# A change to a kernel

A Trainium2 kernel in raw Bass. Each change is traced through the code before it is run; then its result is given, and at the end why.

## The inputs

From the reference program:

~~~python
D_MODEL = 1024
BATCH = 1
SEQ = 1024
DEPTH = 1
HEAD_DIM = 64
N_SB_HEADS = 8
N_FOX_HEADS = 8
D_SB = N_SB_HEADS * HEAD_DIM
D_FOX = N_FOX_HEADS * HEAD_DIM
D_MIX = D_SB + D_FOX
D_IN = 3 * D_SB + 3 * D_FOX + D_MIX + N_FOX_HEADS
Q_BLOCK = 128
EPS = 1e-6
kernel_name = "hybrid_stickbreaking_fox_adaln"
_drawn_inputs = setup_inputs
def setup_inputs(seed: int = 0) -> dict:
    key = jax.random.key(seed)
    ks = jax.random.split(key, 12)
    x = jax.random.normal(ks[0], (BATCH, SEQ, D_MODEL), jnp.float32)
    c = jax.random.normal(ks[1], (BATCH, D_MODEL), jnp.float32)
    w_ada = jax.random.normal(ks[2], (DEPTH, D_MODEL, 3 * D_MODEL), jnp.float32) * (0.1 * D_MODEL ** -0.5)
    b_ada = jax.random.normal(ks[3], (DEPTH, 3 * D_MODEL), jnp.float32) * 0.02
    g_norm = 1.0 + 0.02 * jax.random.normal(ks[4], (DEPTH, D_MODEL), jnp.float32)
    w_in = jax.random.normal(ks[5], (DEPTH, D_MODEL, D_IN), jnp.float32) * (D_MODEL ** -0.5)
    b_f = (jnp.linspace(1.0, 6.0, N_FOX_HEADS, dtype=jnp.float32)[None, :]
           + 0.1 * jax.random.normal(ks[6], (DEPTH, N_FOX_HEADS), jnp.float32))
    g_grp = 1.0 + 0.02 * jax.random.normal(ks[7], (DEPTH, D_MIX), jnp.float32)
    w_out = jax.random.normal(ks[8], (DEPTH, D_MIX, D_MODEL), jnp.float32) * (D_MIX ** -0.5)
    g_final = 1.0 + 0.02 * jax.random.normal(ks[9], (D_MODEL,), jnp.float32)
    return {"x": x, "c": c, "w_ada": w_ada, "b_ada": b_ada, "g_norm": g_norm,
            "w_in": w_in, "b_f": b_f, "g_grp": g_grp, "w_out": w_out, "g_final": g_final}
def setup_inputs(seed=0):
    import zlib
    import numpy as np
    out = dict(_drawn_inputs(seed))
    spreads = {}
    factors = {'g_norm': 3.303, 'g_grp': 5.587, 'g_final': 2.848}
    for name, (base, spread) in spreads.items():
        noise = np.random.default_rng([zlib.crc32(name.encode()), seed]).standard_normal(out[name].shape)
        drawn = base * np.exp(spread * noise) if base else spread * noise
        out[name] = __import__('jax').numpy.asarray(drawn.astype(out[name].dtype))
    for name, factor in factors.items():
        out[name] = (out[name] * factor).astype(out[name].dtype)
    return out
~~~

## The kernel

This version passes the check below. Parts that the changes do not touch are left out, as marked.

~~~python
from contextlib import ExitStack
import numpy as np
import concourse.bass as bass
from concourse import mybir
def hybrid_trunk_kernel(nc, x, x_t, c, w_ada_t, const_cols, w_blocks, w_f, w_out, g_final, identity, out):
    fp32 = mybir.dt.float32
    fp32r = mybir.dt.float32r
    bf16 = mybir.dt.bfloat16
    ALU = mybir.AluOpType
    ACT = mybir.ActivationFunctionType
    P = 128
    SEQ, D = x.shape
    HD = 64
    DC = D // P
# ... lines 15 to 24 left out
    SCALE = HD ** -0.5
# ... lines 26 to 39 left out
    for p in range(PAIRS):
        if p + 1 < PAIRS:
            blocks += [(p + 1, "q"), (p + 1, "k"), (p, "g"), (p + 1, "v")]
        else:
            blocks += [(p, "g")]
    N_FIRST = 4
    F_LO = 32
    F_LATER = 64
    units = [(0, "q", 0), (0, "k", 0), (0, "v", 0), (0, "v", 1), (-1, "f", 0), (-1, "f", 1), (0, "k", 1), (0, "q", 1)]
    units += [(p, kind, h) for p, kind in blocks[N_FIRST:] for h in range(NHALF)]
    block_no = {b: i for i, b in enumerate(blocks)}
    unit_no = {u: i for i, u in enumerate(units)}
    k_units = [i for i, u in enumerate(units) if u[1] == "k"]
    def w_block(p, kind):
        t, j = p % 2, p // 2
        group = 6 + t if kind == "g" else 3 * t + "qkv".index(kind)
        return w_blocks[group * (N_TYPE // P) + j]
    first_pieces = [(th, d) for th in range(NHALF) for d in range(DC)]
    all_units = list(range(UNITS))
    S_PIECE = numbered([(g, j) for g in all_units for j in range(len(pieces(g)))])
    SB_PIECE = numbered([(g, j) for g in all_units if is_sb(g) for j in range(len(pieces(g)))])
    FX_PIECE = numbered([(g, j) for g in all_units if not is_sb(g) for j in range(len(pieces(g)))])
    SB_UNIT = numbered([g for g in all_units if is_sb(g)])
    FX_UNIT = numbered([g for g in all_units if not is_sb(g)])
    piece_list = list(S_PIECE)
# ... lines 65 to 71 stand in the diff
        p, i = g // STEPS, g % STEPS
        if g < UNITS and i == V_STEPS[0] and p + 1 < PAIRS:
            t_items.append(("V", p + 1, 0))
        if g < UNITS and i == V_STEPS[1]:
            t_items.append(("V", p, 1))
        if g < UNITS and (p, i) == (PAIRS - 1, SUMS_AT):
            t_items += [("SS", p - 2, 0), ("SS", p - 1, 0)]
        if g == UNITS:
            t_items.append(("SS", p - 1, 0))
        if g < UNITS:
            t_items += [("T", g, j) for j in range(len(tgroups(g)))]
        if g == 0:
            t_items.append(("V", 0, 0))
    T_ITEM = numbered(t_items)
    T_HI = numbered([e for e in t_items if e[0] != "SS"])
    LO_UNITS = numbered([u for u in units if u[1] != "v"])
    LAST = PAIRS - 1
    Y_SPLIT = numbered([LAST - 1, LAST])
    jobs = [("w", h, m) for h in range(NHALF) for m in range(DC)]
    jobs += [("y", h, m) for m in range(LAST - 2) for h in range(NHALF)]
    job_steps = [(p, i) for p in (1, 3) for i in (1, 2, 5, 6, 8, 9, 10, 12)]
    job_steps += [(LAST - 2, i) for i in (1, 2, 4, 5, 6, 8, 9, 10, 11, 12)]
    JOB_AT = dict(zip(job_steps, range(len(jobs))))
    JOBS_BY = {p: sum(q <= p for q, _ in job_steps) for p in range(-1, PAIRS)}
    QUARTERS = 4
# ... lines 97 to 111 left out
    with ctx:
        def sb(name, shape, dt=fp32):
# ... lines 114 to 147 left out
        work = sb("work", [P, 9, SEQ])
        U = [work[:, 0, :], work[:, 1, :]]
        R = [work[:, 2, :], work[:, 3, :]]
        CUM = [work[:, 4, :], work[:, 5, :]]
        VT = work[:, 6, :]
        O_T = work[:, 7, :]
        G_T = work[:, 8, :]
        sq_sum = sb("sq_sum", [P, 2, SEQ])
        spare = sb("spare", [P, 2, HALF])
        gate_half = spare[:, 0, :]
        o_shift = spare[:, 1, :].rearrange("p (s n) -> p s n", s=2)
        ident = sb("ident", [P, P])
        ident_bf = sb("ident_bf", [P, P], bf16)
        mask_f = sb("mask_f", [P, 2, P])
        mask_bf = sb("mask_bf", [P, 2, P], bf16)
        ones_square = sb("ones", [P, P])
        ones = ones_square[:, 0:1]
        small = sb("small", [P, 200])
        ada = small[:, 0:24]
        b_ada_sb = small[:, 24:48]
        g_norm_sb = small[:, 48:56]
        g_grp_sb = small[:, 56:64]
        a_cols = small[:, 176:184]
        root_first = small[:, 184:185]
        ss_x = small[:, 72:80]
        shift = small[:, 192:200]
        rms_v = small[:, 80:96]
        rms_s = small[:, 96:112]
        rms_y = small[:, 112:128]
        rms_t = small[:, 128:144]
        ss_o = small[:, 144:160]
        b_f_sb = small[0:8, 64:65]
        row_max = small[:, 164:168]
# ... lines 181 to 187 stand in the diff
        SCORE = [psum[:, 2, :], psum[:, 3, :], psum[:, 4, :]]
        TRANS = [psum[:, 5, :], psum[:, 6, :]]
        OUT = psum[:, 7, :]
        s_const = sem("s_const")
        s_x = [sem(f"s_x{i}") for i in range(TB)]
        s_ssx = sem("s_ssx")
        s_xt = sem("s_xt")
        s_diag = sem("s_diag")
        s_rdown = sem("s_rdown")
        s_rall = sem("s_rall")
        s_xscaled = sem("s_xscaled")
        s_xchunk = [sem(f"s_xchunk{i}") for i in range(4)]
        s_xna = sem("s_xna")
        s_xnd = sem("s_xnd")
        s_hfull = sem("s_hfull")
        s_wa = [sem(f"s_wa{i}") for i in range(9)]
        s_c = sem("s_c")
        s_call = sem("s_call")
        s_csig = sem("s_csig")
        s_cact = sem("s_cact")
        s_ada = sem("s_ada")
        s_b1 = sem("s_b1")
        s_acol = sem("s_acol")
        s_rv = sem("s_rv")
        s_rs = sem("s_rs")
# ... lines 213 to 227 left out
        s_plo = sem("s_plo")
        s_f = sem("s_f")
        s_fa = sem("s_fa")
# ... lines 231 to 311 left out
        Z = [G_T, R[0], R[1], VT, CUM[0], G_T, R[0], R[1]]
        RES = Z[STORED:] + [U[1], O_T, U[0]]
        SQUARES = U[0]
        def gate_of(p):
            return GATE_LAST if p == LAST else G_T
        ADA_SLOTS = [VT, O_T, G_T, ada_early[:, 0, :], ada_early[:, 1, :], ada_early[:, 2, :], CUM[1]]
# ... lines 318 to 331 left out
        def _(sp):
            sp.dma_start(CUM[0][0:1, :], c[0:1, :]).then_inc(s_c, 16)
# ... lines 334 to 336 left out
            def load_ada(n):
# ... lines 338 to 340 left out
                if before is not None:
                    sp.wait_ge(s_ada, before + 1)
# ... lines 343 to 428 left out
            for g in range(UNITS):
# ... lines 430 to 433 left out
                if p == 0 and GATE_FROM <= i < GATE_FROM + DC - LATE_SLOTS:
                    load_ada(2 * DC + LATE_SLOTS + i - GATE_FROM)
                if p == 0 and i == GATE_FROM + DC:
                    store_gate()
                if (p, i) in JOB_AT:
                    if len(pending) == 2:
                        store_job(pending.pop(0))
                    load_job(JOB_AT[p, i])
                    pending.append(JOB_AT[p, i])
                elif pending:
                    store_job(pending.pop(0))
                if (p, i) in QUARTER_AT:
                    quarter(QUARTER_AT[p, i])
                if p == LAST:
                    if i == 0:
                        quarter(QUARTERS)
                    if i in X_AT:
                        for n in X_AT[i]:
                            load_x_again(n)
                    for n in SB_AT.get(i - 1, ()):
                        t, h = sb_units[n]
                        k = sb_tiles.index(t)
                        if h == 1 and k < STORED:
                            store_z(k)
                            load_x_again(k + 5)
# ... lines 459 to 469 stand in the diff
                        sp.dma_start(CUM[a], c_dram[p + a:p + a + 1, :].partition_broadcast(P)).then_inc(s_cumb, 16)
            def load_z(n):
                sp.wait_ge(s_zst[n], 16)
                sp.dma_start(RES[sb_tiles[n]], sb_dram[n]).then_inc(s_zld[n], 16)
            sp.wait_ge(s_logit, FX_PIECE[UNITS - 1, 1])
            sp.dma_start(CUM[1], g_final[0:1, :].partition_broadcast(P)).then_inc(s_row, 16)
            sp.wait_ge(s_t, T_ITEM["T", UNITS - 1, 1])
            load_z(0)
            sp.wait_ge(s_sq, squares_added(LAST))
            sp.wait_ge(s_y, PAIRS)
            load_z(1)
            sp.wait_ge(s_t, T_ITEM["SS", LAST, 0])
            load_z(2)
            sp.wait_ge(s_done, TB)
            sp.dma_start(out_tiles[TB - 1][:, 0:HALF], RES[TB - 1][:, 0:HALF]).then_inc(s_store[TB - 1], 16)
            for t in range(TB):
                sp.wait_ge(s_store[t], 16 if t < TB - 1 else 32)
        @block.gpsimd
        def _(pool):
            nc.gpsimd.memset(mask_f[:], 0.0).then_inc(s_mask, 1)
            for part in w_parts(N_FIRST - 1):
                nc.gpsimd.memset(part.bitcast(fp32), 0.0).then_inc(s_fzero, 1)
            pool.wait_ge(s_mask, 1)
            nc.gpsimd.affine_select(out=mask_f[:, 0, :], in_=mask_f[:, 0, :], compare_op=ALU.is_gt, fill=MASKED,
                                    base=0, pattern=[[-1, P]], channel_multiplier=1).then_inc(s_mask, 1)
            nc.gpsimd.affine_select(out=mask_f[:, 1, :], in_=mask_f[:, 1, :], compare_op=ALU.is_ge, fill=MASKED,
                                    base=0, pattern=[[-1, P]], channel_multiplier=1).then_inc(s_mask, 1)
            def split_w(b):
# ... lines 498 to 504 left out
                nc.gpsimd.tensor_scalar(hi, w_raw[:], 1.0, 1.0, ALU.mult, ALU.mult).then_inc(s_whi, 1)
                pool.wait_ge(s_whi, b + 1)
                nc.gpsimd.tensor_tensor(lo, w_raw[:], hi.bitcast(fp32), ALU.subtract).then_inc(s_wlo, 1)
            def do_job(n):
# ... lines 509 to 512 left out
                if kind == "w":
                    pool.wait_ge(s_grow, 16 * (half + 1))
                    nc.gpsimd.tensor_tensor(piece, piece, gate_half, ALU.mult).then_inc(s_jsc, 1)
                    pool.wait_ge(s_jsc, n + 1)
                nc.gpsimd.tensor_scalar(hi.bitcast(fp32r), piece, 1.0, 1.0, ALU.mult, ALU.mult).then_inc(s_jhi, 1)
                pool.wait_ge(s_jhi, n + 1)
                nc.gpsimd.tensor_tensor(piece.bitcast(fp32r), piece, hi, ALU.subtract).then_inc(s_jlo, 1)
            def split_quarter(k):
# ... lines 521 to 523 left out
                nc.gpsimd.tensor_scalar(hi.bitcast(fp32r), piece, 1.0, 1.0, ALU.mult, ALU.mult).then_inc(s_qhi, 1)
                pool.wait_ge(s_qhi, k + 1)
                nc.gpsimd.tensor_tensor(piece.bitcast(fp32r), piece, hi, ALU.subtract).then_inc(s_qlo, 1)
# ... lines 527 to 532 left out
                if m % 2 == 0:
                    flat = stacks[:, 0, :, :, :].rearrange("p h s n -> p (h s) n")
                    pool.dma_start(flat[:, m:m + 2, :], y_split_dram[m]).then_inc(s_ypl[m], 16)
                elif m < 4:
                    hi, lo = y_parts(m)
                    pool.dma_start(lo, y_split_dram[m, :, 0, :]).then_inc(s_ypl[m], 16)
                    pool.dma_start(hi, y_split_dram[m, :, 1, :]).then_inc(s_ypl[m], 16)
                else:
                    pool.dma_start(stacks[:, 1, 0, 0:2, :], y_split_dram[m]).then_inc(s_ypl[m], 16)
            def load_wo(kind, half):
                rows = slice(kind * DC // 2, (kind + 1) * DC // 2)
                cols = slice(half * HALF, (half + 1) * HALF)
                pool.dma_start(h_lo[:, rows, cols], w_split_dram[half, 0, :, rows, :]).then_inc(s_wol[2 * kind + half], 16)
                pool.dma_start(h_hi[:, rows, cols], w_split_dram[half, 1, :, rows, :]).then_inc(s_wol[2 * kind + half], 16)
            def sb_probs(g):
                n = (g % TB + 1) * P
                pool.wait_ge(s_scan, SB_UNIT[g])
                nc.gpsimd.tensor_tensor(U[g % 2][:, 0:n - 1], U[g % 2][:, 0:n - 1], R[g % 2][:, 1:n],
                                        ALU.mult).then_inc(s_prob, 1)
            def fx_probs(g):
                n = (g % TB + 1) * P
                pool.wait_ge(s_inv, FX_UNIT[g])
                nc.gpsimd.tensor_scalar(U[g % 2][:, 0:n], U[g % 2][:, 0:n], row_inv[:, g % 2:g % 2 + 1], 1.0,
                                        ALU.mult, ALU.mult).then_inc(s_prob, 1)
            def gate_pair(p):
# ... lines 558 to 563 stand in the diff
            split_w(N_FIRST)
            sb_probs(0)
            sb_probs(1)
            for g in range(UNITS):
                p, i = g // STEPS, g % STEPS
                if g + 1 < UNITS and not is_sb(g + 1):
# ... lines 570 to 575 stand in the diff
                    add_squares(p - 1)
# ... lines 577 to 582 stand in the diff
                if before in QUARTER_AT:
                    split_quarter(QUARTER_AT[before])
                if (p, i) == (LAST - 1, STEPS - 2):
                    pool.wait_ge(s_score, S_PIECE[LAST * STEPS - 1, 1])
                    load_y_parts(0)
                if (p, i) == (LAST - 1, STEPS - 1):
                    load_y_parts(2)
                    load_y_parts(4)
                if p == LAST:
                    if i == 1:
                        pool.wait_ge(s_score, S_PIECE[g + 1, 0])
                        load_wo(0, 0)
                    if i == 3:
                        pool.wait_ge(s_score, S_PIECE[g + 1, 0])
                        load_wo(0, 1)
                    if i == 6:
                        pool.wait_ge(s_proj, len(units))
                        load_y_parts(1)
                    if i == 7:
                        load_y_parts(3)
                    if i == 8:
                        load_wo(1, 0)
                    if i == 10:
                        load_wo(1, 1)
                    if i == 12:
# ... lines 608 to 611 left out
            nc.gpsimd.tensor_tensor(SQUARES, O_T, O_T, ALU.mult).then_inc(s_sq, 1)
        @block.scalar
        def _(act):
            act.dma_start(ident[:], identity).then_inc(s_id, 16)
            act.dma_start(small[:, 24:65], const_cols).then_inc(s_const, 16)
            act.dma_start(w_f_raw[:], w_f).then_inc(s_wearly[2], 16)
            act.wait_ge(s_call, 1)
            nc.scalar.activation(CUM[1].rearrange("p (a n) -> p a n", a=2), psum[:, 0:2, :], ACT.Sigmoid).then_inc(s_csig, 1)
# ... lines 620 to 631 left out
            def scale_rows(part):
                cols = X_PARTS[part]
                act.wait_ge(s_rn, 5)
                for t in range(2):
                    last = nc.scalar.activation(x_row(t)[:, cols], x_row(t)[:, cols], ACT.Copy, scale=rms_y[:, t:t + 1])
                last.then_inc(s_xna, 1)
            def spread_diagonal():
                act.wait_ge(s_rn, 10)
                for t in range(4, TB):
                    last = nc.scalar.activation(root_diag[:, (t - 4) * P:(t - 3) * P], ident[:], ACT.Copy,
                                                scale=rms_y[:, t:t + 1])
# ... lines 643 to 657 left out
            def norm_columns(d):
                act.wait_ge(s_b1, 1)
                act.wait_ge(s_ada, 2 * d + 2)
                nc.scalar.activation(shift[:, d:d + 1], ada[:, d:d + 1], ACT.Identity, bias=b_ada_sb[:, d:d + 1])
                nc.scalar.activation(a_cols[:, d:d + 1], ada[:, DC + d:DC + d + 1], ACT.Identity,
                                     bias=b_ada_sb[:, DC + d:DC + d + 1],
                                     scale=g_norm_sb[:, d:d + 1]).then_inc(s_acol, 1)
            def h_piece(n):
                th, d = first_pieces[n]
                if th:
                    act.wait_ge(s_xscaled, d + 1)
                    nc.scalar.activation(h_hi[:, d, HALF:SEQ], spare[:, n % 2, :], ACT.Identity,
                                         bias=shift[:, d:d + 1]).then_inc(s_hhi, 1)
# ... lines 671 to 673 left out
                nc.scalar.activation(h_hi[:, d, 0:HALF], X_BANK, ACT.Identity, bias=shift[:, d:d + 1],
                                     scale=a_cols[:, d:d + 1]).then_inc(s_hhi, 1)
                if n >= 2:
                    act.wait_ge(s_hlo, n - 1)
                nc.scalar.activation(spare[:, n % 2, :], X_BANK, ACT.Identity, bias=shift[:, d:d + 1],
                                     scale=a_cols[:, d:d + 1]).then_inc(s_hfull, 1)
            def proj_out(u, first=True, second=True):
                p, kind, th = units[u]
                bank = PROJ[proj_bank(u)]
                st = p % 2
                cols = slice(th * HALF, (th + 1) * HALF)
                if first:
                    act.wait_ge(s_proj, u + 1)
                if kind == "k":
                    for a in range(2):
                        src = bank[a * HD:(a + 1) * HD, :]
                        if a == 0 and first or a == 1 and second:
                            nc.scalar.activation(stacks[0:HD, st, a, 1, cols], src, ACT.Copy)
                            nc.scalar.activation(stacks[HD:P, st, a, 1, cols], src,
                                                 ACT.Copy).then_inc(s_phi if a else s_phk, 1)
                    return
                if not first:
                    return
                if kind == "q":
                    nc.scalar.activation(stacks[0:HD, st, 0, 0, cols], bank[0:HD, :], ACT.Copy, scale=SCALE)
                    nc.scalar.activation(stacks[0:HD, st, 1, 0, cols], bank[HD:P, :], ACT.Copy,
                                         scale=SCALE).then_inc(s_phi, 1)
                elif kind == "v":
                    if p >= 4:
                        act.wait_ge(s_sq, squares_added(p - 2))
                    nc.scalar.activation(VT[:, cols], bank, ACT.Copy).then_inc(s_phi, 1)
                elif kind == "g":
                    if p == LAST:
                        act.wait_ge(s_wlo, len(blocks))
# ... lines 708 to 714 stand in the diff
                    nc.scalar.activation(CUM[1][0:8, cols], bank[at:at + 8, :], ACT.Copy).then_inc(s_phi, 1)
            def scores_out(g):
                for j, (a, e) in enumerate(pieces(g)):
                    if is_sb(g):
                        if j == 0 and g % STEPS < 2 and JOBS_BY[g // STEPS - 1] > 0:
                            n = JOBS_BY[g // STEPS - 1]
                            act.wait_ge(s_jst[g % 2], 16 * len(range(g % 2, n, 2)))
                        if j == 0 and g >= 2:
                            act.wait_ge(s_t, T_ITEM["T", g - 2, len(tgroups(g - 2)) - 1])
                        act.wait_ge(s_score, S_PIECE[g, j])
                        bank = SCORE[(S_PIECE[g, j] - 1) % 3][:, 0:e - a]
                        nc.scalar.activation(U[g % 2][:, a:e], bank, ACT.Sigmoid)
                        nc.scalar.activation(R[g % 2][:, a:e], bank, ACT.Sigmoid, scale=-1.0).then_inc(s_sig, 1)
                if not is_sb(g):
                    n = (g % TB + 1) * P
                    act.wait_ge(s_max, FX_UNIT[g])
                    nc.scalar.activation(U[g % 2][:, 0:n], U[g % 2][:, 0:n], ACT.Exp, bias=neg_max[:, g % 2:g % 2 + 1],
                                         accum_out=row_sum[:, g % 2:g % 2 + 1]).then_inc(s_exp, 1)
            def values_out(q):
                a = (q // (TB // 2)) % 2
                act.wait_ge(s_pv, q + 1)
                if q >= 2:
                    act.wait_ge(s_pvd, q - 1)
                nc.scalar.activation(o_shift[a * HD:(a + 1) * HD, q % 2, :], OUT[HD:P, 0:2 * P],
                                     ACT.Copy).then_inc(s_pvs, 1)
# ... lines 740 to 742 left out
            def vt_out(p, j):
                n = T_ITEM["V", p, j]
                act.wait_ge(s_t, n)
                if (p, j) == (1, 0):
                    act.wait_ge(s_ada, 3 * DC)
# ... lines 748 to 764 left out
            def last_squares():
                assert D == 2 ** (2 * (D.bit_length() // 2))
                t = TB - 1
                for half, done, sums in ((0, s_finh, ss_x[:, t:t + 1]), (1, s_fin, ss_last)):
                    act.wait_ge(done, 1 if half == 0 else TB)
                    place = (t % 2) * D + half * HALF
                    nc.scalar.activation(pt_hi[:].rearrange("p a n -> p (a n)")[:, place:place + HALF],
                                         RES[t][:, half * HALF:(half + 1) * HALF], ACT.Square, scale=D ** -0.5,
# ... lines 773 to 790 left out
            split_first_w(0)
            scale_rows(0)
            split_first_w(1)
            h_piece(0)
            split_first_w(2)
            split_first_w(3)
            scale_rows(1)
            for n in range(1, 2 * DC):
                h_piece(n)
                if n == 6:
                    spread_diagonal()
                if n + 1 < DC:
                    norm_columns(n + 1)
                if n == 1:
                    scale_rows(2)
                if 2 <= n <= 5:
                    row_squares(n + 2)
                if n == 5:
                    x_roots(1)
                if n == DC - 1:
                    roots_down()
                if n == DC:
                    proj_out(0)
                if n == DC + 1:
                    proj_out(1, second=False)
                if n == DC + 2:
# ... lines 817 to 828 stand in the diff
            for u in range(N_FIRST - 1, 2 * N_FIRST - 2):
                proj_out(u)
            for g in range(UNITS):
                p, i = g // STEPS, g % STEPS
                u = 2 * N_FIRST + 8 * p + i // 2
                if p == LAST and i == SUMS_AT + 1:
                    act.wait_ge(s_rv, 3)
                    nc.scalar.activation(rms_s[:, 0:TB], rms_v[:, 0:TB], ACT.Sqrt).then_inc(s_rs, 1)
                if i == V_STEPS[0] and p + 1 < PAIRS:
                    vt_out(p + 1, 0)
                if i == V_STEPS[1]:
                    vt_out(p, 1)
                    if p >= 1:
                        square_pair(p - 1)
# ... lines 843 to 850 stand in the diff
                if g == 0:
                    for first_u in range(2 * N_FIRST - 2, 2 * N_FIRST):
                        proj_out(first_u)
                    vt_out(0, 0)
                if i % 2 == 1 and u < len(units):
                    proj_out(u, second=False)
                if i % 2 == 0 and 2 * N_FIRST < u < len(units) + 1:
# ... lines 858 to 863 stand in the diff
            act.wait_ge(s_pv, GROUPS)
            for t in range(TB):
                if t < TB - 1:
                    final_square(t)
                else:
                    last_squares()
                if t >= 1:
                    store(t - 1)
            act.wait_ge(s_done, TB + 1)
            act.dma_start(out_tiles[TB - 1][:, HALF:], RES[TB - 1][:, HALF:]).then_inc(s_store[TB - 1], 16)
        @block.vector
        def _(dve):
            refined = [0]
            def inverse_root(y, v, s, t, number):
                steps = refined[0]
                dve.wait_ge(s_rs, number)
                nc.vector.reciprocal(y, s).then_inc(s_rn, 1)
                dve.wait_ge(s_rn, steps + 1)
                nc.vector.tensor_tensor(t, y, y, ALU.mult).then_inc(s_rn, 1)
                dve.wait_ge(s_rn, steps + 2)
                nc.vector.tensor_tensor(t, t, v, ALU.mult).then_inc(s_rn, 1)
                dve.wait_ge(s_rn, steps + 3)
                nc.vector.tensor_scalar(t, t, -0.5, 1.5, ALU.mult, ALU.add).then_inc(s_rn, 1)
                dve.wait_ge(s_rn, steps + 4)
                nc.vector.tensor_tensor(y, y, t, ALU.mult).then_inc(s_rn, 1)
                dve.wait_ge(s_rn, steps + 5)
                refined[0] += 5
            def mean_square(v, ss, n):
                nc.vector.tensor_scalar(v, ss, 1.0 / n, EPS, ALU.mult, ALU.add).then_inc(s_rv, 1)
# ... lines 893 to 898 left out
            def scale_rows(part):
                cols = X_PARTS[part]
                for t in range(2, 4):
                    last = nc.vector.tensor_scalar(x_row(t)[:, cols], x_row(t)[:, cols], rms_y[:, t:t + 1], None,
                                                   ALU.mult)
# ... lines 904 to 911 left out
            nc.vector.tensor_tensor(CUM[0].rearrange("p (a n) -> p a n", a=2), psum[:, 0:2, :],
                                    CUM[1].rearrange("p (a n) -> p a n", a=2), ALU.mult).then_inc(s_cact, 1)
            dve.wait_ge(s_cact, 1)
            def ada_column(n):
# ... lines 916 to 918 left out
                nc.vector.tensor_tensor_reduce(out=stage, in0=stage, in1=CUM[0], scale=1.0, scalar=0.0,
                                               op0=ALU.mult, op1=ALU.add,
                                               accum_out=ada[:, col:col + 1]).then_inc(s_ada, 1)
            dve.wait_ge(s_const, 16)
            nc.vector.scalar_tensor_tensor(out=b_ada_sb[:, DC:2 * DC], in0=b_ada_sb[:, DC:2 * DC], scalar=1.0,
                                           in1=g_norm_sb, op0=ALU.add, op1=ALU.mult).then_inc(s_b1, 1)
            def split_first_w(b):
                hi, lo = w_parts(b)
                dve.wait_ge(s_whi, b + 1)
                if blocks[b][1] == "f":
                    nc.vector.tensor_tensor(lo[:, :, F_LATER + F_LO:F_LATER + F_LO + 8], raw_of(b),
                                            hi[:, :, 0:8].bitcast(fp32), ALU.subtract)
                    nc.vector.tensor_tensor(hi[:, :, F_LO:F_LO + 8], raw_of(b), hi[:, :, 0:8].bitcast(fp32),
                                            ALU.subtract).then_inc(s_wlo, 1)
                    return
                nc.vector.tensor_tensor(lo, raw_of(b), hi.bitcast(fp32), ALU.subtract).then_inc(s_wlo, 1)
            def scale_x(n):
# ... lines 936 to 939 left out
                nc.vector.scalar_tensor_tensor(out=spare[:, n % 2, :], in0=x_late[:, d, :], scalar=a_cols[:, d:d + 1],
                                               in1=roots[:], op0=ALU.mult, op1=ALU.mult).then_inc(s_xscaled, 1)
            def h_lo_piece(n):
                th, d = first_pieces[n]
                if th:
                    dve.wait_ge(s_hhi, n + 1)
                    nc.vector.scalar_tensor_tensor(out=h_lo[:, d, HALF:SEQ], in0=spare[:, n % 2, :],
                                                   scalar=shift[:, d:d + 1], in1=h_hi[:, d, HALF:SEQ].bitcast(fp32),
                                                   op0=ALU.add, op1=ALU.subtract).then_inc(s_hlo, 1)
                    return
                dve.wait_ge(s_hfull, n + 1)
                nc.vector.tensor_tensor(h_lo[:, d, 0:HALF], spare[:, n % 2, :], h_hi[:, d, 0:HALF].bitcast(fp32),
                                        ALU.subtract).then_inc(s_hlo, 1)
            def proj_out(u, first=True, second=True):
# ... lines 954 to 959 left out
                if kind == "k":
                    for a in range(2):
                        if a == 0 and first or a == 1 and second:
# ... lines 963 to 966 left out
                            for half in range(2):
                                last = nc.vector.tensor_tensor(
                                    stacks[half * HD:(half + 1) * HD, st, a, 2, cols], bank[a * HD:(a + 1) * HD, :],
                                    stacks[0:HD, st, a, 1, cols].bitcast(fp32), ALU.subtract)
                            if a == 1:
                                last.then_inc(s_plo, 1)
# ... lines 973 to 976 left out
                if kind == "q":
                    for a in range(2):
                        last = nc.vector.scalar_tensor_tensor(
                            out=stacks[HD:P, st, a, 0, cols], in0=bank[a * HD:(a + 1) * HD, :], scalar=SCALE,
                            in1=stacks[0:HD, st, a, 0, cols].bitcast(fp32), op0=ALU.mult, op1=ALU.subtract)
                    last.then_inc(s_plo, 1)
                elif kind == "g":
                    gate = gate_of(p)[:, cols]
                    nc.vector.scalar_tensor_tensor(out=gate, in0=bank, scalar=g_grp_sb[:, p_col(p):p_col(p) + 1],
                                                   in1=gate, op0=ALU.mult, op1=ALU.mult).then_inc(s_plo, 1)
                else:
                    nc.vector.tensor_tensor(G_T[0:8, cols], bank[F_LATER * th:F_LATER * th + 8, :], CUM[1][0:8, cols],
                                            ALU.add).then_inc(s_plo, 1)
            def p_col(p):
                return (p % 2) * (PAIRS // 2) + p // 2
            def scores_out(g):
                n = (g % TB + 1) * P
                if is_sb(g):
                    dve.wait_ge(s_sig, SB_PIECE[g, len(pieces(g)) - 1])
                    nc.vector.tensor_tensor_scan(R[g % 2][:, 0:n][:, ::-1], R[g % 2][:, 0:n][:, ::-1],
                                                 R[g % 2][:, 0:n][:, ::-1], 1.0, ALU.mult,
# ... lines 998 to 1006 left out
                for j, (a, e) in enumerate(pieces(g)):
                    dve.wait_ge(s_score, S_PIECE[g, j])
                    nc.vector.tensor_tensor_reduce(
                        out=U[slot][:, a:e], in0=SCORE[(S_PIECE[g, j] - 1) % 3][:, 0:e - a],
                        in1=CUM[unit(g)[1]][:, a:e], scale=1.0, scalar=LOWEST, op0=ALU.add, op1=ALU.max,
# ... lines 1012 to 1018 left out
            def values_out(q):
# ... lines 1020 to 1025 left out
                nc.vector.tensor_tensor(O_T[a * HD:(a + 1) * HD, qb * P:(qb + 2) * P], OUT[0:HD, 0:2 * P],
                                        o_shift[a * HD:(a + 1) * HD, q % 2, :], ALU.add).then_inc(s_pvd, 1)
            def vt_out(p, j):
# ... lines 1029 to 1031 left out
                for a in range(2):
                    last = nc.vector.tensor_tensor(v_stack[:, p % 2, a, 4 * j:4 * j + 4, HD:P],
                                                   bank[:, :, a * HD:(a + 1) * HD],
                                                   v_stack[:, p % 2, a, 4 * j:4 * j + 4, 0:HD].bitcast(fp32),
                                                   ALU.subtract)
                last.then_inc(s_tfree, 1)
            def squares_out(p):
                n = T_ITEM["SS", p, 0]
                dve.wait_ge(s_t, n)
                if p == LAST:
                    dve.wait_ge(s_tfree, T_ITEM["SS", p - 2, 0])
                cols = slice((p % 2) * TB, (p % 2 + 1) * TB)
                nc.vector.tensor_tensor(ss_o[:, cols], TRANS[(n - 1) % 2][:, 0:TB], ss_o[:, cols],
                                        ALU.add).then_inc(s_tfree, 1)
            def pt_out(g):
                for j, (a, e) in enumerate(tgroups(g)):
                    n = T_ITEM["T", g, j]
                    dve.wait_ge(s_thi, T_HI["T", g, j])
                    bank = TRANS[(n - 1) % 2][:, 0:(e - a) * P].rearrange("p (b q) -> p b q", q=P)
                    q0 = (g % 2) * P
                    nc.vector.tensor_tensor(pt_lo[:, a:e, q0:q0 + P], bank, pt_hi[:, a:e, q0:q0 + P].bitcast(fp32),
                                            ALU.subtract).then_inc(s_tfree, 1)
            def sb_part_out(n):
                t, h = sb_units[n]
                k = sb_tiles.index(t)
                half = Z[k][:, h * HALF:(h + 1) * HALF]
                dve.wait_ge(s_opb, n + 1)
# ... lines 1059 to 1073 stand in the diff
                hi, lo = y_parts(m)
                n = Y_SPLIT[m]
                nc.vector.tensor_copy(hi, source).then_inc(s_yhi, 1)
                dve.wait_ge(s_yhi, n)
                nc.vector.tensor_tensor(lo, source, hi.bitcast(fp32), ALU.subtract).then_inc(s_ylo, 1)
            def columns(d):
                ada_column(2 * d)
                ada_column(2 * d + 1)
            columns(0)
            columns(1)
            x_roots(0)
            scale_rows(0)
            split_first_w(0)
            split_first_w(1)
            h_lo_piece(0)
            split_first_w(2)
            split_first_w(3)
            scale_rows(1)
            columns(2)
            for n in range(1, 2 * DC):
                if n == DC:
                    scale_x(n)
                if n >= DC and n + 1 < 2 * DC:
                    scale_x(n + 1)
                h_lo_piece(n)
# ... lines 1099 to 1114 left out
            for g in range(UNITS):
                p, i = g // STEPS, g % STEPS
                if g + 1 < UNITS and not is_sb(g + 1):
                    inverse_sum(g + 1)
                u = 2 * N_FIRST + 8 * p + i // 2
                if p == LAST and i > SB_FROM:
                    for n in range(SB_AT[i].start - (i == SB_FROM + 1), SB_AT[i].stop):
                        sb_part_out(n)
                if i == V_STEPS[0] and p + 1 < PAIRS:
                    vt_out(p + 1, 0)
                if i == V_STEPS[1]:
                    vt_out(p, 1)
                if g % 2 == 0 and g >= 2:
                    values_out(g // 2 - 1)
                if p == 0 and GATE_FROM <= i < GATE_FROM + DC:
                    ada_column(2 * DC + i - GATE_FROM)
                if p == 0 and i == GATE_FROM + DC:
                    dve.wait_ge(s_ada, 3 * DC)
                    nc.vector.scalar_tensor_tensor(out=a_cols[:], in0=ada[:, 2 * DC:3 * DC], scalar=1.0,
                                                   in1=b_ada_sb[:, 2 * DC:3 * DC], op0=ALU.add,
                                                   op1=ALU.add).then_inc(s_gate, 1)
                if p == LAST and i == SUMS_AT:
                    squares_out(p - 2)
                    squares_out(p - 1)
                    dve.wait_ge(s_tfree, T_ITEM["SS", LAST - 1, 0])
                    mean_square(rms_v[:, 0:TB], ss_o[:, 0:TB], N_TYPE)
# ... lines 1141 to 1148 stand in the diff
                if g + 2 < UNITS:
                    scores_out(g + 2)
                if g == 0:
                    for first_u in range(2 * N_FIRST - 2, 2 * N_FIRST):
                        proj_out(first_u)
                    vt_out(0, 0)
                if i % 2 == 1 and u < len(units):
# ... lines 1156 to 1161 stand in the diff
            nc.vector.tensor_tensor(GATE_LAST, GATE_LAST, O_T, ALU.mult).then_inc(s_y, 1)
            dve.wait_ge(s_y, PAIRS)
            split_y(LAST, GATE_LAST)
            squares_out(LAST)
            dve.wait_ge(s_tfree, T_ITEM["SS", LAST, 0])
            mean_square(rms_v[:, TB:2 * TB], ss_o[:, TB:2 * TB], N_TYPE)
            dve.wait_ge(s_rv, 4)
            inverse_root(rms_y[:, TB:2 * TB], rms_v[:, TB:2 * TB], rms_s[:, TB:2 * TB], rms_t[:, TB:2 * TB], 4)
            def add_parts(t):
                if t < TB - 1:
                    dve.wait_ge(s_op, t + 1)
                if sb_tiles.index(t) < STORED:
                    dve.wait_ge(s_zld[sb_tiles.index(t)], 16)
                elif t == 0:
                    dve.wait_ge(s_osb, len(sb_units))
                tile = RES[t].rearrange("p (a n) -> p a n", a=2)
                if t == TB - 1:
                    for half, in_psum, done in ((0, s_oph, s_finh), (1, s_op, s_fin)):
                        dve.wait_ge(in_psum, 1 if half == 0 else TB)
                        nc.vector.scalar_tensor_tensor(out=tile[:, half, :], in0=psum[:, 2 * (t % 4) + half, :],
                                                       scalar=rms_y[:, TB + t:TB + t + 1], in1=tile[:, half, :],
                                                       op0=ALU.mult, op1=ALU.add).then_inc(done, 1)
                    return
                nc.vector.scalar_tensor_tensor(out=tile, in0=psum[:, 2 * (t % 4):2 * (t % 4) + 2, :],
                                               scalar=rms_y[:, TB + t:TB + t + 1], in1=tile, op0=ALU.mult,
                                               op1=ALU.add).then_inc(s_fin, 1)
            def mean_of_tile(t):
                if t == TB - 1:
                    dve.wait_ge(s_fsq, TB + 1)
                    nc.vector.scalar_tensor_tensor(out=row_max[:, t % 2:t % 2 + 1], in0=ss_x[:, t:t + 1], scalar=EPS,
                                                   in1=ss_last, op0=ALU.add, op1=ALU.add).then_inc(s_rv, 1)
# ... lines 1193 to 1195 left out
            def final_norm(t):
# ... lines 1197 to 1199 left out
                for cols in [slice(0, D)] if t < TB - 1 else [slice(0, HALF), slice(HALF, D)]:
                    nc.vector.scalar_tensor_tensor(out=RES[t][:, cols], in0=RES[t][:, cols],
                                                   scalar=row_inv[:, slot:slot + 1], in1=CUM[1][:, cols],
                                                   op0=ALU.mult, op1=ALU.mult).then_inc(s_done, 1)
# ... lines 1204 to 1212 left out
        def _(pe):
# ... lines 1214 to 1288 left out
            def proj(u, first, last_chunk):
# ... lines 1290 to 1293 left out
                if first == 0:
                    pe.wait_ge(s_wlo, b + 1)
                    earlier = [v for v in range(u) if proj_bank(v) == proj_bank(u)]
                    if earlier:
# ... lines 1298 to 1300 left out
                        else:
                            pe.wait_ge(s_plo, LO_UNITS[before])
# ... lines 1303 to 1309 left out
            def scores(g):
                p, a, qb = unit(g)
                q = stacks[:, p % 2, a, 0, qb * P:(qb + 1) * P]
                if g == 0:
                    pe.wait_ge(s_plo, LO_UNITS[p, "k", 0])
                if g == 2:
                    pe.wait_ge(s_phi, unit_no[0, "v", 0] + 1)
                if g == 4 or g % STEPS == 0 and g > 0:
                    pe.wait_ge(s_plo, max(LO_UNITS[p, "k", 1], LO_UNITS[p, "q", 1]))
# ... lines 1319 to 1340 left out
            def transpose_v(p, j):
                pe.wait_ge(s_phi, unit_no[p, "v", j] + 1)
                if (p, j) == (0, 0):
                    pe.wait_ge(s_plo, LO_UNITS[-1, "f", 1])
# ... lines 1345 to 1366 left out
            def values(q):
# ... lines 1368 to 1370 left out
                if q == 0:
                    pe.wait_ge(s_plo, LO_UNITS[0, "q", 1])
# ... lines 1373 to 1390 left out
            def sb_part(n):
# ... lines 1392 to 1399 left out
                if n < 2:
                    pe.wait_ge(s_plo, LO_UNITS[LAST, "g", n])
# ... lines 1402 to 1425 left out
            for half in range(NHALF):
                last = nc.tensor.matmul(psum[:, half, :], ones_square[0:1, :], CUM[0][0:1, half * HALF:(half + 1) * HALF],
# ... lines 1428 to 1504 left out
~~~

## The check

Each version is built for the chip and then run in the instruction-level simulator with its race detector on. The run must end, and the outputs must be finite and agree with the reference within bounds. A version can fail by a data race, a semaphore race, a deadlock, NaN or inf, wrong values, a read of memory that it has not written, or a refusal by the build. The simulator fills memory that was never written with NaN and refuses most reads of bytes that still belong to an earlier tile. The race detector takes semaphore waits and drains, with what follows from them, as order. Queue order serves between TensorE's matmuls and transposes, except in the row-tile case below; on another engine it does not order a compute instruction's write after an earlier compute instruction's read, whatever the distance. It also counts as data races, when nothing orders them, two engines on one PSUM bank and 32-partition quadrant, reads included; two matmuls from different row tiles of one tiling mode into one bank and quadrant; and two Pool instructions in which different Q7 cores both read or both write the same 16 partitions, the cores being counted from each operand's start partition. A wait on an engine's compute instruction covers its earlier compute instructions. Most reads of SBUF or PSUM bytes last written under another tensor's name are refused, padding included.

## Change 1, to the kernel above

~~~diff
--- before.py
+++ after.py
@@ -65,7 +65,7 @@
     SUMS_AT = 4
     def squares_added(p):
         return max(0, p - 1)
-    FORGET_AT = 9
+    FORGET_PARTS, FORGET_LOGS, FORGET_SCAN = 0, 7, 8
     V_STEPS = [STEPS - 2, 2]
     t_items = []
     for g in all_units + [UNITS]:
@@ -181,7 +181,6 @@
         neg_max = small[:, 168:170]
         row_sum = small[:, 170:172]
         row_inv = small[:, 172:174]
-        bf_neg = small[0:8, 174:175]
         ss_last = small[:, 175:176]
         psum = ctx.enter_context(nc.psum_tensor("psum", [P, 8, 512], fp32))
         PROJ = [psum[:, i, :] for i in range(8)]
@@ -459,11 +458,11 @@
                 if i == 2 and 1 <= p < LAST:
                     sp.wait_ge(s_y, p)
                     sp.dma_start(y_dram[p - 1], G_T).then_inc(s_yst, 16)
-                if g == FORGET_AT + 2:
-                    sp.wait_ge(s_f, 4)
+                if g == FORGET_SCAN + 2:
+                    sp.wait_ge(s_f, 5)
                     sp.dma_start(c_dram, CUM[0][0:8, :]).then_inc(s_cum, 16)
                     sp.wait_ge(s_cum, 16)
-                if i == (3 if p else FORGET_AT + 2) and p % 2 == 0:
+                if i == (3 if p else FORGET_SCAN + 2) and p % 2 == 0:
                     if p >= 2:
                         sp.wait_ge(s_logit, FX_PIECE[p * STEPS - 1, 1])
                     for a in range(2):
@@ -558,6 +557,16 @@
                 pool.wait_ge(s_pvd, (p + 1) * STEPS // 2)
                 pool.wait_ge(s_plo, LO_UNITS[p, "g", 1])
                 nc.gpsimd.tensor_tensor(G_T, G_T, O_T, ALU.mult).then_inc(s_y, 1)
+            def forget_parts():
+                pool.wait_ge(s_plo, LO_UNITS[-1, "f", 1])
+                nc.gpsimd.tensor_scalar(CUM[1][0:8, :], G_T[0:8, :], b_f_sb, 0.0, ALU.add, ALU.max).then_inc(s_f, 1)
+                pool.wait_ge(s_f, 1)
+                nc.gpsimd.tensor_scalar(G_T[0:8, :], G_T[0:8, :], b_f_sb, 0.0, ALU.add, ALU.min).then_inc(s_f, 1)
+            def forget_parts_joined():
+                pool.wait_ge(s_f, 2)
+                nc.gpsimd.tensor_tensor(CUM[1][0:8, :], G_T[0:8, :], CUM[1][0:8, :], ALU.subtract).then_inc(s_f, 1)
+                pool.wait_ge(s_f, 3)
+                nc.gpsimd.tensor_scalar(G_T[0:8, :], G_T[0:8, :], -1.0, 1.0, ALU.mult, ALU.mult).then_inc(s_f, 1)
             def add_squares(p):
                 pool.wait_ge(s_sqa, p + 1)
                 nc.gpsimd.tensor_tensor(sq_sum[:, p % 2, :], sq_sum[:, p % 2, :], VT, ALU.add).then_inc(s_sq, 1)
@@ -570,6 +579,8 @@
                     fx_probs(g + 1)
                 if g + 2 < UNITS and is_sb(g + 2):
                     sb_probs(g + 2)
+                if g == FORGET_PARTS + 1:
+                    forget_parts_joined()
                 if i == 0 and p >= 1:
                     gate_pair(p - 1)
                 if i == 3 and p >= 3:
@@ -577,6 +588,8 @@
                 b = N_FIRST + 4 * p + i // 4 + 1
                 if i % 4 == 0 and b < len(blocks):
                     split_w(b)
+                if g == FORGET_PARTS:
+                    forget_parts()
                 before = (p, i - 1)
                 if before in JOB_AT:
                     do_job(JOB_AT[before])
@@ -708,7 +721,7 @@
                     elif p >= 1:
                         act.wait_ge(s_yst, 16 * p)
                     else:
-                        act.wait_ge(s_f, 4)
+                        act.wait_ge(s_f, 5)
                     nc.scalar.activation(gate_of(p)[:, cols], bank, ACT.Sigmoid).then_inc(s_phi, 1)
                 else:
                     at = F_LATER * th + F_LO
@@ -817,12 +830,10 @@
                     proj_out(1, first=False)
                 if n == DC + 3:
                     proj_out(2)
-            def forget_sums():
-                act.wait_ge(s_plo, LO_UNITS[-1, "f", 1])
-                nc.scalar.activation(CUM[1][0:8, :], G_T[0:8, :], ACT.Abs, bias=b_f_sb).then_inc(s_fa, 1)
+            def forget_logs():
+                act.wait_ge(s_f, 3)
+                nc.scalar.activation(CUM[1][0:8, :], CUM[1][0:8, :], ACT.Exp).then_inc(s_fa, 1)
                 act.wait_ge(s_fa, 1)
-                nc.scalar.activation(CUM[1][0:8, :], CUM[1][0:8, :], ACT.Exp, scale=-1.0).then_inc(s_fa, 1)
-                act.wait_ge(s_fa, 2)
                 nc.scalar.activation(CUM[1][0:8, :], CUM[1][0:8, :], ACT.Ln, bias=1.0).then_inc(s_fa, 1)
             scores_out(0)
             scores_out(1)
@@ -843,8 +854,6 @@
                 if g % 2 == 0 and g >= 2:
                     values_out(g // 2 - 1)
                 pt_out(g)
-                if g == FORGET_AT:
-                    forget_sums()
                 scores_first = g + 2 < UNITS and is_sb(g + 2)
                 if scores_first:
                     scores_out(g + 2)
@@ -858,6 +867,8 @@
                     proj_out(u - 1, first=False)
                 if g + 2 < UNITS and not scores_first:
                     scores_out(g + 2)
+                if g == FORGET_LOGS:
+                    forget_logs()
             values_out(GROUPS - 1)
             act.wait_ge(s_rv, 4)
             nc.scalar.activation(rms_s[:, TB:2 * TB], rms_v[:, TB:2 * TB], ACT.Sqrt).then_inc(s_rs, 1)
@@ -1059,15 +1070,10 @@
                 dve.wait_ge(s_xr[k], 16)
                 nc.vector.scalar_tensor_tensor(out=half, in0=PROJ[n % 2], scalar=rms_y[:, t:t + 1], in1=half,
                                                op0=ALU.mult, op1=ALU.add).then_inc(s_osb, 1)
-            def forget_sums():
-                nc.vector.tensor_scalar(bf_neg, b_f_sb, -1.0, None, ALU.mult).then_inc(s_f, 1)
-                dve.wait_ge(s_f, 1)
-                dve.wait_ge(s_fa, 1)
-                nc.vector.tensor_scalar(G_T[0:8, :], G_T[0:8, :], -1.0, bf_neg, ALU.mult, ALU.add).then_inc(s_f, 1)
-                dve.wait_ge(s_f, 2)
-                nc.vector.tensor_scalar(G_T[0:8, :], G_T[0:8, :], 0.0, None, ALU.max).then_inc(s_f, 1)
-                dve.wait_ge(s_f, 3)
-                dve.wait_ge(s_fa, 3)
+            def forget_scan():
+                dve.wait_ge(s_ada, 3 * DC)
+                dve.wait_ge(s_f, 4)
+                dve.wait_ge(s_fa, 2)
                 nc.vector.tensor_tensor_scan(CUM[0][0:8, :], G_T[0:8, :], CUM[1][0:8, :], 0.0, ALU.add,
                                              ALU.add).then_inc(s_f, 1)
             def split_y(m, source):
@@ -1141,8 +1147,6 @@
                 if p == LAST and i == SUMS_AT + 1:
                     inverse_root(rms_y[:, 0:TB], rms_v[:, 0:TB], rms_s[:, 0:TB], rms_t[:, 0:TB], 3)
                 pt_out(g)
-                if g == FORGET_AT:
-                    forget_sums()
                 if p == LAST and i == 1:
                     dve.wait_ge(s_y, LAST)
                     split_y(LAST - 1, G_T)
@@ -1156,6 +1160,8 @@
                     proj_out(u, second=False)
                 if i % 2 == 0 and 2 * N_FIRST < u < len(units) + 1:
                     proj_out(u - 1, first=False)
+                if g == FORGET_SCAN:
+                    forget_scan()
             values_out(GROUPS - 1)
             dve.wait_ge(s_pvd, GROUPS)
             dve.wait_ge(s_plo, LO_UNITS[LAST, "g", 1])
~~~

### Trace

1. The hunks in order.
- `FORGET_AT = 9` becomes `FORGET_PARTS, FORGET_LOGS, FORGET_SCAN = 0, 7, 8`.
- The view `bf_neg` (`small[0:8, 174:175]`) goes.
- sync: the store of `CUM[0][0:8]` waits for `s_f` 5 and sits at g = 10 instead of 11. The broadcasts into `CUM[a]` for p = 0 move to i = 10.
- gpsimd: `forget_parts` and `forget_parts_joined` are added, four instructions on `CUM[1][0:8]` and `G_T[0:8]`, called at g = 0 and g = 1.
- scalar: the gate of pair 0 waits for `s_f` 5. `forget_sums` becomes `forget_logs` (Exp, Ln), called at the end of g = 7.
- vector: `forget_sums` becomes `forget_scan`, called at the end of g = 8, with waits on `s_ada` 24, `s_f` 4 and `s_fa` 2.

2. Arithmetic. With z = logit + b_f, the old code formed ln(1 + exp(-|z|)) in `CUM[1]` and max(-z, 0) in `G_T`. The new code gives `CUM[1]` = max(z,0), then `G_T` = min(z,0), then `CUM[1]` = `G_T` - `CUM[1]` = min - max = -|z|. Exp with no scale therefore gives exp(-|z|), and Ln with `bias=1.0` follows. The last Pool instruction makes `G_T` = -min(z,0) = max(-z,0). For z = 3: parts 3 and 0, joined -3, G 0. For z = -2: parts 0 and -2, joined -2, G 2. The scan receives the same two operands as before.

3. Are the Pool instructions ordered among themselves? Increment 1 writes `CUM[1]` and reads `G_T`; `pool.wait_ge(s_f, 1)` precedes the in-place minimum. `pool.wait_ge(s_f, 2)` precedes the subtract, which reads both. `pool.wait_ge(s_f, 3)` precedes the negation, which overwrites `G_T` after the subtract read it. All four start at partition 0 and cover 8 rows, so one Q7 core handles them. Each dependency has its own completion wait.

4. Are the inputs ready at g = 0? `G_T[0:8]` is written by the vector `proj_out` of the two f units, which also reads `CUM[1][0:8]`. `LO_UNITS` numbers q0, k0, f0, f1 as 1, 2, 3, 4, so `pool.wait_ge(s_plo, LO_UNITS[-1, "f", 1])` is a wait for 4. It covers both writes and the last read of `CUM[1]`. The Pool queue has no printed wait on `s_const` for `b_f_sb`, but the vector queue executed `dve.wait_ge(s_const, 16)` much earlier, so reaching `s_plo` 4 carries the DMA with it.

5. Operand rules: the tensors are fp32 in SBUF, with no PSUM. The scalar pair is one `[8, 1]` fp32 column plus an immediate, like `row_inv` with 1.0 in `fx_probs`. Subtract on Pool is already used in `split_w`. Max and min are elementwise operations with one tensor input. The Trainium skill does not list ALU operations forbidden on GpSimd.

6. Scalar engine. `act.wait_ge(s_f, 3)` orders Exp after the subtract's write. The fourth Pool instruction may still run, but it touches only `G_T`, while Exp touches only `CUM[1]`. Exp raises `s_fa` to 1, `act.wait_ge(s_fa, 1)` follows, and Ln raises it to 2. The old third increment is gone, and the only printed outside wait is now for 2. A function missing from the active set would give garbage, but the Trainium skill's page on activation LUTs says the back end places a load before each activation that needs one.

7. Semaphore values. `s_f`: Pool supplies 1 to 4, and the scan supplies 5 after `dve.wait_ge(s_f, 4)`. No other printed instruction raises it, so the waits for 3, 4 and 5 each have one meaning. Both outside waits for the old final value 4 (sync and the pair-0 gate) were changed to 5.

8. Does the scan overwrite `CUM[0]` under a reader? `ada_column` reads `CUM[0]` as `in1`. In the old code the vector engine's own `s_f` waits covered those reads; now those increments come from Pool. The replacement is `dve.wait_ge(s_ada, 3 * DC)`, 24. The last column's instruction increments 24 on completion, so all reads are finished.

9. Can that wait be met? Vector columns 16 to 23 run at i = `GATE_FROM` to `GATE_FROM + 7`, and the scan is at the end of i = 8. Column 23 must precede it, which needs `GATE_FROM` at most 1. With 2, the vector queue would wait for its own later instruction. The value is in a left-out line. The old placement at 9, after the block at `GATE_FROM + DC`, fits 1 but does not prove it. This stays an open risk.

10. Scalar at g = 9: u = 8 + 4 = 12 is `(0, "g", 0)`, whose sigmoid into `G_T` waits for `s_f` 5. Scalar has already issued `forget_logs` at g = 7, so `s_fa` 2 does not depend on it. Vector reaches the scan at the end of g = 8; there u = 12 is even-step work on unit 11, not the gate. Its `scores_out(10)` needs scalar sigmoids issued in scalar iteration 8, before the blocked gate. Pool needs vector's prologue and the early scans to reach g = 1. No cycle appears in these lines. Increment 5 also closes the scan's read of `G_T` before the sigmoid writes it.

11. Sync at g = 10: the wait for 5 orders the store after the scan. `s_cum` 16 then precedes the broadcasts, so `CUM[0]` is not overwritten during its store. The scan read `CUM[1]`, so increment 5 covers that as well. Remaining ada loads are issued by iteration 8 or earlier if `GATE_FROM` is 1, before this wait; a load in iteration 10 would also stand ahead of it. Readers for pair 1 begin near g = 14.

12. `CUM[1]` is in `ADA_SLOTS`, and Pool now fills its rows from g = 0 rather than g = 9. Would a late weight column land there between? The slot choice and some of the waits in `load_ada` are left out. The f units already copy into `CUM[1][0:8]` in the prologue, so a preloaded late column there would already be damaged; a column loaded after the f units cannot be excluded. The same holds for `G_T`, except that its rows had to survive until g = 9 before, so no late column can use it. `act.wait_ge(s_ada, 3 * DC)` before V of pair 1 suggests the late slots overlap another buffer.

13. Removed pieces: `bf_neg` has no remaining printed reader, and the old `s_fa` 1 wait protected `G_T` from being changed under Abs. That reader no longer exists. No printed line still names `FORGET_AT`.

14. Weighing: a self-wait on `s_ada` is the first possible failure if `GATE_FROM` exceeds 1, and a late column in `CUM[1]` is the second; neither is shown. The riskiest new access is the scan's write to `CUM[0][0:8]` after the ada reads, closed by `dve.wait_ge(s_ada, 3 * DC)`. The forecast is that the version passes.

Verdict before the run: it passes the check (chance of passing: 80 in 100).

### Result

The version passed the check.

## Why change 1 passed

A near version failed with a data race:

~~~text
RaceCondition: Single-core race (core 0)
WRITE(work) without proper synchronization with prior op READ(work) which is DVE instruction #154, but this WRITE is only synchronized with DVE instructions through #149.
Prior Instruction I-2918 : DVE TENSOR_TENSOR_REDUCE wait:S[s_wa8]>=64 out=[dt.float32@v_stack_early0_54_set+3072:[[4096, 128], [1, 1024]], dt.float32@small_set+23:[[200, 128], [1, 1]]] in=[dt.float32@v_stack_early0_54_set+3072:[[4096, 128], [1, 1024]], dt.float32@work_set+4096:[[9216, 128], [1, 1024]], 0, 1] isa_opcode=174 verify=True op_name=TENSOR_TENSOR_REDUCE rd1_en=True subdim=0 shape=CustomDveShape.TTSS imm2=0.0 row=1 perf_max=0 stateful=False 
[cut]
~~~

From that version to this one:

~~~diff
--- before.py
+++ after.py
@@ -66,5 +66,5 @@
     def squares_added(p):
         return max(0, p - 1)
-    FORGET_PARTS, FORGET_LOGS, FORGET_SCAN = 1, 7, 8
+    FORGET_PARTS, FORGET_LOGS, FORGET_SCAN = 0, 7, 8
     V_STEPS = [STEPS - 2, 2]
     t_items = []
@@ -563,4 +563,5 @@
                 pool.wait_ge(s_f, 1)
                 nc.gpsimd.tensor_scalar(G_T[0:8, :], G_T[0:8, :], b_f_sb, 0.0, ALU.add, ALU.min).then_inc(s_f, 1)
+            def forget_parts_joined():
                 pool.wait_ge(s_f, 2)
                 nc.gpsimd.tensor_tensor(CUM[1][0:8, :], G_T[0:8, :], CUM[1][0:8, :], ALU.subtract).then_inc(s_f, 1)
@@ -579,6 +580,6 @@
                 if g + 2 < UNITS and is_sb(g + 2):
                     sb_probs(g + 2)
-                if g == FORGET_PARTS:
-                    forget_parts()
+                if g == FORGET_PARTS + 1:
+                    forget_parts_joined()
                 if i == 0 and p >= 1:
                     gate_pair(p - 1)
@@ -588,4 +589,6 @@
                 if i % 4 == 0 and b < len(blocks):
                     split_w(b)
+                if g == FORGET_PARTS:
+                    forget_parts()
                 before = (p, i - 1)
                 if before in JOB_AT:
@@ -1069,4 +1072,5 @@
                                                op0=ALU.mult, op1=ALU.add).then_inc(s_osb, 1)
             def forget_scan():
+                dve.wait_ge(s_ada, 3 * DC)
                 dve.wait_ge(s_f, 4)
                 dve.wait_ge(s_fa, 2)
~~~

The easiest place to break was the scan's write of `CUM[0][0:8, :]`. `ada_column` reads the same rows through `in1=CUM[0]`. The check's rule is that queue order on the vector engine does not order a write after an earlier read.

In the kernel before the change `forget_sums` stood at g = 9 and waited on `s_f` increments of its own queue, issued after the columns. Waits on those covered the reads. The change gives increments 1 to 4 to Pool, so `dve.wait_ge(s_f, 4)` no longer says anything about the latest columns. `dve.wait_ge(s_ada, 3 * DC)` restores the order: its 24th increment comes with column 23.

The near version lacks that wait. The message names the prior read: DVE #154, a TENSOR_TENSOR_REDUCE with output `small_set+23` (ada column 23) and input `work_set+4096`. A `work` row is 1024 elements, so 4096 is row 4, `CUM[0]`. The write is ordered only after DVE instructions through #149. The writer's own line is cut. In the printed code the writers of row 4 from g = 0 up to the last pair are the scan and the broadcasts, and the broadcasts wait for the scan through `s_f` 5; the writes through `Z[4]` and `RES[1]` come in or after the last pair, behind the vector queue's wait for `s_ada` 24 at `GATE_FROM + DC`, so the scan is the write that can lack this order. The two versions also differ in where the Pool parts are called, but the added `s_ada` wait is the one that orders this pair. A simulator pass does not show what the chip would do with the unordered pair.

The trace in hindsight. The forecast was right. Step 8 decided it: the vector engine's own `s_f` waits went to Pool, and `dve.wait_ge(s_ada, 3 * DC)`, 24, replaces them. 

Steps 9 and 12 rested on left-out lines. The pass shows that the wait for 24 could be met, so column 23 is issued before the scan and `GATE_FROM` is at most 1. It is likely exactly 1: at 0, the printed wait at `GATE_FROM + DC` would run at g = 8, before the scan, and the near version would not have raced on column 23. The doubt about a late column in `CUM[1]` is closed for the simulated run, and column 23 is seen staged in `v_stack_early0_54_set`.

To carry over. When some of an engine's semaphore increments move to another engine, list the earlier reads on the old engine that its waits covered as a side effect, and check that each later write over those bytes still has a wait covering them.
